# Modulated bidirectional state-space block with pooling, routed experts and final norm

A Trainium2 kernel in raw Bass, and a series of changes to it. Each change is traced through the code, then its result is given.

Raw engine programs run side by side and are ordered only by semaphores: `sp` streams weights, `pe` multiplies and transposes, `act` and `dve` evacuate PSUM and do the pointwise work, and `pool` does window sums and indirect DMAs. After normalisation, convolution, state scans and routing, each token is scattered into two slots of `slot_token`, in tiles of 128 slots that each use one expert. A loop of `k_tiles` trips then gathers the next tile's rows of `h2_dram` into `xg` (tile 0's are gathered ahead of it), turns them, forms the current tile's gate and up products in `psb[0]` and `psb[1]`, and forms down products in `psb[6]` and `psb[7]`. `act` and `dve` each copy one half into `yo`, and `act` stores it to `slot_out`. Finally `pool` gathers each token's two expert rows into `ygb`, and the result is normalised and written to `y_out`.

## The inputs

The reference program's inputs, by name, type and shape:

~~~text
x_prompt: float32 [1, 128, 1024]
x_sample: float32 [1, 512, 1024]
state_ssm: float32 [1, 1, 2, 16, 64, 128]
c: float32 [1, 1024]
c_ctx: float32 [1024]
w_ada: float32 [1, 1024, 6144]
b_ada: float32 [1, 6144]
norm1_w: float32 [1, 1024]
w_in: float32 [1, 1024, 3616]
conv_w: float32 [1, 4, 1536]
conv_b: float32 [1, 1536]
dt_bias: float32 [1, 2, 16]
a_log: float32 [1, 2, 16]
d_skip: float32 [1, 2, 16]
ssd_norm_w: float32 [1, 1024]
pool_w: float32 [1, 4, 256, 256]
pool_scale: float32 [1, 1024]
w_out: float32 [1, 2048, 1024]
norm2_w: float32 [1, 1024]
w_router: float32 [1024, 16]
router_bias: float32 [16]
w_gate: float32 [1, 16, 1024, 512]
w_up: float32 [1, 16, 1024, 512]
w_down: float32 [1, 16, 512, 1024]
final_norm_w: float32 [1024]
~~~

## The kernel

This version passes the check below. Parts that the changes do not touch are left out, as marked.

~~~python
from contextlib import ExitStack
import numpy as np
import concourse.bass as bass
import concourse.mybir as mybir
from concourse.alu_op_type import AluOpType as ALU
F32 = mybir.dt.float32
BF16 = mybir.dt.bfloat16
I32 = mybir.dt.int32
ACT = mybir.ActivationFunctionType
AX_X = mybir.AxisListType.X
P = 128
D = 1024
KT = D // P
CTX, LAT = 128, 512
TOK = CTX + LAT
NJ = TOK // P
GRID_W = 64
ROWS = LAT // GRID_W
H, HD, N = 16, 64, 128
HG = H // 2
E, EG, EPG = 16, 4, 4
FF = 512
FT = FF // P
CONVF = 12
WINDOWS = (2, 4, 8, 16)
EPS = 1e-6
BIG = 1e30
MAX_TILES = 26
SLOTS = MAX_TILES * P
RING = 3
CHUNK = 4096
C_ID, C_TRIF, C_TRIB, C_ONES = 0, 128, 256, 384
C_P16, C_P4, C_ITEM, C_STEP, C_TOKEN = 512, 528, 532, 560, 564
C_ALL = 572
B_STRICT, B_MASK, B_STACK, B_ALL = 0, 128, 384, 416
XDD_ORDER = ((0, 0), (1, 0), (0, 1), (1, 4), (0, 2), (1, 3), (0, 3), (1, 2))
V_ADA, V_N1, V_N2, V_CW, V_CB, V_PS, V_SN, V_C = 0, 96, 112, 128, 176, 188, 196, 204
V_ALL = 220
R_RB, R_DTB, R_ALOG, R_DSK = 0, 16, 48, 80
R_ALL = 112
INV_ALL = 4 * TOK
class Steps:
    def __init__(self, eng, sem):
        self.eng, self.sem, self.n = eng, sem, 0
    def __call__(self, ins):
        self.n += 1
        ins.then_inc(self.sem, 1)
        self.eng.wait_ge(self.sem, self.n)
def trunk_kernel(nc, consts, bconsts, vecs, rows, inv, fnorm, x, states0, w_ring, w_dt, w_pool, w_router,
                 w_exp, y_out, s_out):
    ctx = ExitStack()
    with ctx:
        def sb(name, shape, dt=F32):
            return ctx.enter_context(nc.sbuf_tensor(name, shape, dt))
        def sem(name):
            return ctx.enter_context(nc.semaphore(name))
        ada_rows = nc.dram_tensor("ada_rows", [4, 2, D], F32).ap()
        h2_dram = nc.dram_tensor("h2_dram", [TOK, D], F32).ap()
        slot_token = nc.dram_tensor("slot_token", [SLOTS, 1], I32).ap()
        slot_out = nc.dram_tensor("slot_out", [SLOTS - P, D], F32).ap()
        ring = sb("ring", [P, RING, CHUNK])
        ex = sb("ex", [P, 12288])
        zs = sb("zs", [P, NJ, D])
        xs = sb("xs", [P, NJ, D])
        bcT = sb("bcT", [P, 4, TOK])
        btok = sb("btok", [P, NJ, 2 * N])
        gT = sb("gT", [P, NJ, 2, P])
        uT = sb("uT", [P, KT, TOK])
        hT = sb("hT", [P, KT, TOK])
        cst = sb("cst", [P, C_ALL])
        vec = sb("vec", [P, V_ALL])
        row = sb("row", [P, R_ALL])
# ... lines 73 to 80 left out
        stat = sb("stat", [P, 16])
        eps_col = sb("eps_col", [P, 1])
        dts = sb("dts", [P, 8, NJ * 32])
        ada_s = sb("ada_s", [P, 64])[:, :]
# ... lines 85 to 94 left out
        XP = 131 + 515
# ... lines 96 to 98 left out
        PB = 3900
# ... lines 100 to 109 left out
        hf = hT[:, :, :].rearrange("p k t -> p (k t)")
        uf = uT[:, :, :].rearrange("p k t -> p (k t)")
        bf_ = bcT[:, :, :].rearrange("p f t -> p (f t)")
        btf = btok[:, :, :].rearrange("p j n -> p (j n)")
        bcst = hf[:, 0:B_ALL]
        tabT = [bf_[0:96, d * 320:(d + 1) * 320].bitcast(BF16) for d in range(2)]
        yt = [bf_[:, 640:1152], ex[:, 11776:12288]]
        wbufs = [ex[:, 10240 + i * 512:10240 + (i + 1) * 512].rearrange("p (q t) -> p q t", q=4) for i in range(3)]
        sout = [hf[:, d * D:(d + 1) * D] for d in range(2)]
        split_r = [hf[0:32, 2048:2048 + TOK], hf[0:32, 2700:2700 + TOK]]
        mid = hf[0:32, 3400:3720].bitcast(BF16)
        adaT = hf[0:64, 3800:3928]
        junk_x = uf[:, 0:D]
        junk_y = btf[:, 0:D]
        junk_z = hf[:, 4 * D:5 * D]
        zero_i = uf[:, D:D + MAX_TILES].bitcast(I32)
        zero_f = uf[:, 2 * D:3 * D]
        MASK4 = maskb[:, :, :].unsqueeze(1).to_broadcast([P, 2, 2, P])
        def wbuf(i):
            return wbufs[i % 3]
        psb = [ctx.enter_context(nc.psum_tensor(f"bank{i}", [P, 512], F32)) for i in range(8)]
        s_const = sem("constants_loaded")
        s_x = sem("x_loaded")
        s_ring = [sem(f"ring_{i}_loaded") for i in range(RING)]
        s_used = sem("ring_chunks_used")
        s_wdt = sem("dt_weights_loaded")
        s_inv = sem("inverse_counts_loaded")
        s_pw = sem("pool_weights_loaded")
        s_st0 = sem("initial_states_loaded")
        s_cast = sem("constants_cast")
        s_rs = sem("inverse_rms_ready")
        s_dve = sem("dve_steps")
# ... lines 142 to 196 left out
        s_h2 = sem("h2_ready")
        s_h2s = [sem(f"h2_stored_{i}") for i in range(2)]
        s_h2t = sem("h2_transposed")
        s_h2T = sem("h2_feature_major")
        s_lg = sem("logits_ready")
        s_wr = sem("router_weights_loaded")
        s_lm = sem("logits_shifted")
        s_le = sem("logits_exponentiated")
        s_oh = sem("choices_ready")
        s_rk = sem("ranks_ready")
        s_rt = sem("routing_ready")
        s_zero = sem("slot_tokens_cleared")
        s_sc = sem("slot_tokens_scattered")
        s_w_in = [sem(f"expert_chunk_{c}_loaded") for c in range(6)]
        s_idx = sem("slot_tokens_loaded")
        s_xg = sem("tokens_gathered")
        s_begun = sem("gathers_begun")
        s_xtp = sem("gathered_transposed")
        s_xgT = sem("gathered_feature_major")
        s_gu = sem("gate_up_products")
        s_sg = sem("gates_activated")
        s_ac = sem("expert_activations")
        s_dn = sem("down_products")
        s_yo = sem("expert_outputs_copied")
        s_yst = sem("expert_outputs_stored")
        s_yg = [sem(f"expert_rows_gathered_{i}") for i in range(2)]
        s_fin = sem("final_sum_ready")
        s_fss = sem("final_squares_summed")
        s_fo = sem("final_output_ready")
        s_ost = [sem(f"outputs_stored_{i}") for i in range(2)]
# ... lines 227 to 241 left out
        yo = hf[:, 3072:3072 + D]
        g2row = uf[:, 0:2 * D].rearrange("p (c d) -> p c d", c=2)
        fnrow = uf[:, 2 * D:3 * D]
        fout = [uf[:, 3 * D + i * D:3 * D + (i + 1) * D] for i in range(2)]
        ygb = zf
        ri = sb("ri", [P, 64], I32)
# ... lines 248 to 253 left out
        NCH = 23
        @block.sync
        def _(sp):
            sp.dma_start(cst[:], consts).then_inc(s_const, 16)
            sp.dma_start(bcst, bconsts).then_inc(s_const, 16)
            sp.dma_start(vec[:], vecs).then_inc(s_const, 16)
            sp.dma_start(row[:], rows.to_broadcast([P, R_ALL])).then_inc(s_const, 16)
            for j in range(NJ):
                sp.dma_start(xt[:, j, :], x[j * P:(j + 1) * P, :]).then_inc(s_x, 16)
            for n in range(NCH):
                if n >= RING:
                    sp.wait_ge(s_used, n - RING + 1)
                sp.dma_start(ring[:, n % RING, :], w_ring[n]).then_inc(s_ring[n % RING], 16)
                if n == 3:
                    sp.dma_start(wdt, w_dt).then_inc(s_wdt, 16)
                if n == 6:
                    sp.wait_ge(s_hs, KT)
                    sp.wait_ge(s_hc, KT)
                    sp.dma_start(invb, inv.to_broadcast([P, INV_ALL])).then_inc(s_inv, 16)
            sp.wait_ge(s_dg, NJ * HG)
            sp.wait_ge(s_yc, 2 * NJ)
            sp.wait_ge(s_off, 2 * (NJ - 1))
            for c in range(6):
                sp.dma_start(ex[:, c * 2048:(c + 1) * 2048], w_exp[0, c]).then_inc(s_w_in[c], 16)
            sp.wait_ge(s_rt, 1)
            k_tiles = sp.value_load(ri[0:1, 60:61], min_val=16, max_val=25)
            with sp.Fori(1, k_tiles) as i:
                e = sp.value_load(ri[0:1, bass.ds(i, 1)], min_val=0, max_val=E - 1)
                for c in range(6):
                    if c < FT:
                        sp.wait_ge(s_gu, i * FT + (c + 1 - FT))
                    else:
                        sp.wait_ge(s_dn, i * 2 + (c - FT + 1 - 2))
                    sp.dma_start(ex[:, c * 2048:(c + 1) * 2048], w_exp[e, c]).then_inc(s_w_in[c], 16)
            for j in range(NJ):
                sp.wait_ge(s_fo, j + 1)
                sp.dma_start(y_out[j * P:(j + 1) * P, :], fout[j % 2]).then_inc(s_ost[j % 2], 16)
            sp.wait_ge(s_ost[0], 48)
            sp.wait_ge(s_ost[1], 32)
            sp.wait_ge(s_sout, 32)
        @block.tensor
        def _(pe):
            pe.wait_ge(s_silc, 1)
            pe.wait_ge(s_const, 64)
            def ada_chunk(n, m0):
                pe.wait_ge(s_ring[n % RING], 16 * (n // RING + 1))
                w = ring[:, n % RING, :].rearrange("p (k c) -> p k c", k=KT)
                for m in range(4):
                    for k in range(KT):
                        mm = pe.matmul(psb[0][:, 2 * (m0 + m):2 * (m0 + m) + 2], w[:, k, m * P:(m + 1) * P],
                                       silc[:, 2 * k:2 * k + 2], start=(k == 0), stop=(k == KT - 1))
                mm.then_inc(s_used, 1)
# ... lines 306 to 309 left out
            for k in range(KT):
# ... lines 311 to 314 left out
                for j in range(NJ):
                    o = psb[q + 1][:, 0:P] if j == 0 else psb[q][:, (j - 1) * P:j * P]
                    mm = pe.transpose(o, xt[:, j, k * P:(k + 1) * P], ident)
                mm.then_inc(s_xtr, 1)
# ... lines 319 to 326 left out
            def turn_conv(t):
                f = t if t < 2 else t + 2
                pe.wait_ge(s_cs, f + 1)
                if t >= 1:
                    pe.wait_ge(s_tok, t)
                src = bcT[:, t, :] if t < 2 else xsT[t % 2]
                for j in range(NJ):
                    o = psb[1][:, 0:P] if j == 0 else psb[0][:, (j - 1) * P:j * P]
                    mm = pe.transpose(o, src[:, j * P:(j + 1) * P], ident)
                mm.then_inc(s_ttr, 1)
            for f in range(20):
                n = 4 + f // 4
                pe.wait_ge(s_ring[n % RING], 16 * (n // RING + 1))
                if f >= 3:
                    pe.wait_ge(s_pad if f - 3 < CONVF else s_vr, f - 2 if f - 3 < CONVF else f - 2 - CONVF)
                w = ring[:, n % RING, :].rearrange("p (k c) -> p k c", k=KT)
                q = 2 + 2 * (f % 3)
# ... lines 344 to 348 left out
                if f % 4 == 3:
                    pe.wait_ge(s_fm, f + 1)
                    pe.sem_inc(s_used, 1)
                if f == 1:
                    pe.wait_ge(s_a, 1)
# ... lines 354 to 364 left out
            for half_ in range(2):
# ... lines 366 to 368 left out
                for j in range(NJ):
                    i = half_ * NJ + j
                    if i < 6:
                        pe.wait_ge(s_vr, 8)
                    else:
                        pe.wait_ge(s_zs, i - 5)
                    for k in range(KT):
# ... lines 376 to 398 left out
            for d, tri in ((0, trif), (1, trib)):
                q = 2 + 2 * d
                for j in range(NJ):
                    o = psb[q + 1][0:32, 0:P] if j == 0 else psb[q][0:32, (j - 1) * P:j * P]
                    mm = pe.matmul(o, a_[:, j * 32:(j + 1) * 32], tri, start=True, stop=True)
                mm.then_inc(s_tab, 1)
            for j in range(NJ):
                for g in range(2):
                    i = 2 * j + g
                    o = psb[6 + i // 4][:, (i % 4) * P:(i % 4 + 1) * P] if i < 8 else \
                        psb[1][:, (i % 4) * P:(i % 4 + 1) * P]
                    mm = pe.matmul(o, bcT[:, g, j * P:(j + 1) * P], bcT[:, 2 + g, j * P:(j + 1) * P],
# ... lines 411 to 416 left out
            for n, (d, j) in enumerate(XDD_ORDER):
                pe.wait_ge(s_xdd, n + 1)
                if j == 0:
                    for i in range(8):
                        mm = pe.matmul(psb[2 + 2 * d + i // 4][:, (i % 4) * P:(i % 4 + 1) * P],
                                       xdd[:, n % 2, i * P:(i + 1) * P],
                                       btok[:, 0, (i // 4) * N:(i // 4 + 1) * N], start=True, stop=True)
                else:
                    if n == 3:
                        pe.wait_ge(s_adc, 1)
# ... lines 427 to 435 left out
            def exponents(i):
                j, hh = i // HG, 2 * (i % HG)
                o = psb[4 + i % 3]
                if i >= 3:
                    pe.wait_ge(s_ex, i - 2)
                pe.matmul(o[:, :], idb[:, :], MASK4, start=True, stop=False, skip_group_check=True)
                for q in range(4):
                    h, d = hh + q // 2, q % 2
                    c = d * H + h
                    mm = pe.matmul(o[:, q * P:(q + 1) * P], stackb[:, c:c + 1].to_broadcast([96, P]),
                                   tabT[d][:, j * P:(j + 1) * P], start=False, stop=True,
                                   skip_group_check=True)
                mm.then_inc(s_e, 1)
# ... lines 449 to 463 left out
            def from_states(jg):
                j, g = jg // 2, jg % 2
                if jg >= 3:
                    pe.wait_ge(s_yc, jg)
                for d in range(2):
                    si = j - 1 if d == 0 else 4 + j - 1
                    mm = pe.matmul(psb[2 + d][:, :], bcT[:, 2 + g, j * P:(j + 1) * P],
                                   st[:, si, g * 512:(g + 1) * 512], start=True, stop=True)
                mm.then_inc(s_off, 1)
            def turn_y(j):
                pe.wait_ge(s_yn, j + 1)
                for hf_ in range(2):
                    if 2 * j + hf_ >= 1:
                        pe.wait_ge(s_yT, 2 * j + hf_)
                    for q in range(4):
                        k = 4 * hf_ + q
                        mm = pe.transpose(psb[7][:, q * P:(q + 1) * P], zs[:, j, k * P:(k + 1) * P], ident)
                    mm.then_inc(s_ytr, 1)
            NS = NJ * HG
# ... lines 483 to 495 left out
            for hf_ in range(2):
                for c in range(2):
# ... lines 498 to 500 left out
                    for j in range(NJ):
                        b = (5 * hf_ + j) % 8
                        if hf_ == 1 and c == 0 and j >= 3:
                            pe.wait_ge(s_x1, j - 2)
                        src = hT if c == 0 else uT
                        for k in range(KT):
                            mm = pe.matmul(psb[b][:, :], src[:, k, j * P:(j + 1) * P], w[:, k, :],
# ... lines 508 to 527 left out
            for j in range(NJ):
                for i in range(j + 1):
                    pe.matmul(psb[5][:, j * E:(j + 1) * E], strictb[:, :] if i == j else onesb[:, :],
                              onehotb[:, i * E:(i + 1) * E], start=(i == 0), stop=(i == j))
            for i in range(NJ):
# ... lines 533 to 535 left out
            pe.wait_ge(s_rt, 1)
            k_tiles = pe.value_load(ri[0:1, 60:61], min_val=16, max_val=25)
            def turn_tokens():
                for k in range(KT):
                    mm = pe.transpose(psb[2 + k // 4][:, (k % 4) * P:(k % 4 + 1) * P],
                                      xg[:, k * P:(k + 1) * P], ident)
                mm.then_inc(s_xtp, 1)
            pe.wait_ge(s_xg, 16)
            turn_tokens()
            with pe.Fori(0, k_tiles) as i:
                pe.wait_ge(s_xgT, i * 2 + 2)
                for c in range(FT):
                    pe.wait_ge(s_w_in[c], i * 16 + 16)
                    pe.wait_ge(s_ac, i * FT + (c + 1))
                    w = ex[:, c * 2048:(c + 1) * 2048].rearrange("p (a k f) -> p a k f", a=2, k=KT)
                    for a in range(2):
                        for k in range(KT):
                            mm = pe.matmul(psb[c % 2][:, a * P:(a + 1) * P], w[:, a, k, :], xgT[:, k, :],
                                           start=(k == 0), stop=(k == KT - 1))
                    mm.then_inc(s_gu, 1)
                pe.wait_ge(s_xg, i * 16 + 32)
                turn_tokens()
                pe.wait_ge(s_ac, i * FT + (FT + 2))
                pe.wait_ge(s_yo, i * 2)
                for c in range(2):
                    pe.wait_ge(s_w_in[FT + c], i * 16 + 16)
                    w = ex[:, (FT + c) * 2048:(FT + c + 1) * 2048].rearrange("p (k d) -> p k d", k=2)
                    for k in range(2):
                        for hf_ in range(2):
                            mm = pe.matmul(psb[6 + hf_][:, :], aT[:, 2 * c + k, :],
                                           w[:, k, hf_ * 512:(hf_ + 1) * 512],
                                           start=(c == 0 and k == 0), stop=(c == 1 and k == 1),
                                           skip_group_check=True)
                    mm.then_inc(s_dn, 1)
        @block.scalar
        def _(act):
            def inverse_rms(col, n=1):
                r = stat[:, col:col + n]
                act.activation(r, r, ACT.Ln, scale=1.0 / D, bias=eps_col[:, :]).then_inc(s_rs, 1)
                rs_steps[0] += 2
                act.wait_ge(s_rs, rs_steps[0] - 1)
                act.activation(r, r, ACT.Exp, scale=-0.5).then_inc(s_rs, 1)
            rs_steps = [0]
            act.wait_ge(s_const, 64)
            act.activation(silc[:, :], vec[:, V_C:V_C + 16], ACT.Silu).then_inc(s_silc, 1)
            act.activation(nega[:, :], row[:, R_ALOG:R_ALOG + 32], ACT.Exp).then_inc(s_soft, 1)
            for j in range(NJ):
                act.wait_ge(s_x, 16 * NJ)
                act.activation(junk_x, xt[:, j, :], ACT.Square, accum_out=stat[:, j:j + 1]).then_inc(s_ss, 1)
                act.wait_ge(s_ss, j + 1)
            act.wait_ge(s_cast, 1)
            inverse_rms(0, NJ)
            act.wait_ge(s_mod, 1)
            act.wait_ge(s_cast, 1)
            for k in range(KT):
                act.wait_ge(s_xtr, k + 1)
                act.activation(hT[:, k, CTX:TOK], psb[2 + 2 * (k % 3)][:, :], ACT.Identity,
                               bias=modB[:, 2 * k + 1:2 * k + 2], scale=modA[:, 2 * k + 1:2 * k + 2]).then_inc(s_hs, 1)
            act.wait_ge(s_soft, 2)
            act.activation(sc1, sc0, ACT.Exp, scale=-1.0).then_inc(s_soft, 1)
            act.wait_ge(s_soft, 4)
            act.activation(ncum, etot, ACT.Ln).then_inc(s_soft, 1)
            def silu_conv(f):
                act.wait_ge(s_conv, f + 1)
                t = f if f < 2 else f - 2
                dst = bcT[:, f, :] if f < 4 else xsT[t % 2]
                if f >= 6:
                    act.wait_ge(s_ttr, t - 1)
                act.activation(dst[:, 0:CTX], cacc[f % 2][:, 0:CTX], ACT.Silu, bias=vec[:, V_CB + f:V_CB + f + 1])
                act.activation(dst[:, CTX:TOK], cacc[f % 2][:, 131:643], ACT.Silu,
                               bias=vec[:, V_CB + f:V_CB + f + 1]).then_inc(s_cs, 1)
            act.wait_ge(s_cast, 2)
            for f in range(20):
                act.wait_ge(s_fm, f + 1)
                q = 2 + 2 * (f % 3)
                if f < CONVF:
# ... lines 612 to 614 left out
                    act.activation(xpad[f % 2][:, 132:132 + LAT], psb[q][:, :], ACT.Copy).then_inc(s_pad, 1)
                else:
                    g = f - CONVF
                    if g >= 2:
# ... lines 619 to 656 left out
            def exps(i):
                j, hh = i // HG, 2 * (i % HG)
                act.wait_ge(s_e, i + 1)
                if i >= 3:
                    act.wait_ge(s_dg, i - 2)
                for q in range(4):
                    c = j * 32 + (q % 2) * H + hh + q // 2
                    mm = act.activation(wbuf(i)[:, q, :], psb[4 + i % 3][:, q * P:(q + 1) * P], ACT.Exp,
                                        bias=ncum[:, c:c + 1])
                mm.then_inc(s_ex, 1)
            def square_y(j):
                act.wait_ge(s_yc, 2 * (j + 1))
                act.activation(junk_y, zs[:, j, :], ACT.Square, accum_out=stat[:, 5 + j:6 + j]).then_inc(s_ys, 1)
                act.wait_ge(s_ys, j + 1)
                inverse_rms(5 + j)
            def copy_y(j):
                if j == 0:
                    act.wait_ge(s_sout, 32)
                    act.wait_ge(s_ads, 16)
                for hf_ in range(2):
                    act.wait_ge(s_ytr, 2 * j + hf_ + 1)
                    for q in range(4):
                        k = 4 * hf_ + q
                        mm = act.activation(hT[:, k, j * P:(j + 1) * P], psb[7][:, q * P:(q + 1) * P],
                                            ACT.Copy, scale=vec[:, V_SN + k:V_SN + k + 1])
                    mm.then_inc(s_yT, 1)
            for i in range(NJ * HG):
# ... lines 684 to 701 left out
            def copy_h2(j):
                act.wait_ge(s_h2t, j + 1)
                if j >= 1:
                    act.wait_ge(s_lg, j)
                act.activation(h2T[:, 0:4, :], psb[2][:, :].rearrange("p (k t) -> p k t", k=4),
                               ACT.Copy).then_inc(s_h2T, 1)
                act.dma_start(h2_dram[j * P:(j + 1) * P, :], h2bufs[j % 2]).then_inc(s_h2s[j % 2], 16)
            for j in range(NJ):
                act.wait_ge(s_x1, NJ + j + 1)
                act.activation(junk_z, x1[:, j, :], ACT.Square, accum_out=stat[:, 10 + j:11 + j]).then_inc(s_x1s, 1)
                act.wait_ge(s_x1s, j + 1)
                inverse_rms(10 + j)
                if j >= 1:
                    copy_h2(j - 1)
# ... lines 716 to 718 left out
            act.wait_ge(s_rt, 1)
            k_tiles = act.value_load(ri[0:1, 60:61], min_val=16, max_val=25)
            def copy_tokens(n):
                act.wait_ge(s_xtp, n)
                act.activation(xgT[:, 0:4, :], psb[2][:, :].rearrange("p (k t) -> p k t", k=4),
                               ACT.Copy).then_inc(s_xgT, 1)
            copy_tokens(1)
            with act.Fori(0, k_tiles) as i:
                for c in range(FT):
                    act.wait_ge(s_gu, i * FT + (c + 1))
                    act.wait_ge(s_ac, i * FT + (c + 1))
                    act.activation(sg[c % 2], psb[c % 2][:, 0:P], ACT.Silu).then_inc(s_sg, 1)
                copy_tokens(i + 2)
                act.wait_ge(s_dn, i * 2 + 2)
                act.wait_ge(s_yst, i * 16)
                act.activation(yo[:, 0:512], psb[6][:, :], ACT.Copy).then_inc(s_yo, 1)
                act.wait_ge(s_yo, i * 2 + 2)
                act.dma_start(slot_out[bass.ds(i * P, P), :], yo).then_inc(s_yst, 16)
            act.wait_ge(s_yst, k_tiles * 16)
            for j in range(NJ):
                act.wait_ge(s_fin, j + 1)
                act.activation(junk_z, x1[:, j, :], ACT.Square, accum_out=stat[:, j:j + 1]).then_inc(s_fss, 1)
                act.wait_ge(s_fss, j + 1)
                inverse_rms(j)
        @block.gpsimd
        def _(pool):
            step = Steps(pool, s_pool)
            pool.wait_ge(s_const, 64)
            pool.tensor_copy(idb[:, :], ident)
            pool.tensor_copy(maskb[:, :, :], bcst[:, B_MASK:B_MASK + 256].rearrange("p (a b) -> p a b", a=2))
            pool.tensor_copy(strictb[:, :], bcst[:, B_STRICT:B_STRICT + P])
            pool.tensor_copy(onesb[:, :], ones)
            pool.tensor_copy(stackb[:, :], bcst[0:96, B_STACK:B_STACK + 32])
            pool.memset(zero_i, 0)
            pool.memset(zero_f, 0.0)
            pool.memset(eps_col[:, :], EPS)
            pool.tensor_tensor(dsum[:, :], row[:, R_DSK:R_DSK + H], row[:, R_DSK + H:R_DSK + 2 * H],
                               ALU.add).then_inc(s_cast, 1)
            pool.wait_ge(s_cast, 1)
            pool.dma_start(slot_token.rearrange("(p c) o -> p (c o)", p=P), zero_i).then_inc(s_zero, 16)
            for t in range(E, MAX_TILES - 1):
                pool.dma_start(slot_out[t * P:(t + 1) * P, :], zero_f).then_inc(s_zero, 16)
            pool.wait_ge(s_hs, KT)
            pool.wait_ge(s_hc, KT)
            pool.memset(xpad[0], 0.0)
            pool.memset(xpad[1], 0.0).then_inc(s_cast, 1)
            pool.wait_ge(s_zero, 16 * (MAX_TILES - E))
            pool.wait_ge(s_inv, 16)
            iv = [(invb[:, g * TOK:g * TOK + CTX], invb[:, g * TOK + CTX:(g + 1) * TOK]) for g in range(4)]
            for f in range(8):
                g = f // 2
                w = WINDOWS[g]
                lw = g + 1
                v = vraw[f % 2]
                pool.wait_ge(s_vr, f + 1)
                L = CTX + w - 1
                step(pool.memset(pa[:, 0:L], 0.0))
                step(pool.tensor_copy(pa[:, w // 2:w // 2 + CTX], v[:, 0:CTX]))
                src, dst = pa, pb_
                for q in range(lw):
                    L -= 1 << q
                    step(pool.tensor_tensor(dst[:, 0:L], src[:, 0:L], src[:, (1 << q):(1 << q) + L], ALU.add))
                    src, dst = dst, (pc if dst is pb_ else pb_)
                step(pool.tensor_tensor(dst[:, 0:CTX], src[:, 0:CTX], iv[g][0], ALU.mult))
                step(pool.tensor_tensor(uT[:, f, 0:CTX], dst[:, 0:CTX], v[:, 0:CTX], ALU.subtract))
                L = GRID_W + w - 1
                def grid(b, n, ww=None):
                    ww = ww or L0
                    return b[:, 0:n * ww].rearrange("p (r c) -> p r c", r=n)
# ... lines 788 to 792 left out
                for q in range(lw):
                    L -= 1 << q
                    s3, d3 = grid(src, ROWS), grid(dst, ROWS)
                    step(pool.tensor_tensor(d3[:, :, 0:L], s3[:, :, 0:L], s3[:, :, (1 << q):(1 << q) + L], ALU.add))
                    src, dst = dst, (pc if dst is pb_ else pb_)
                col = grid(src, ROWS)[:, :, 0:GRID_W]
                if w // 2 >= ROWS:
                    n = ROWS // 2
                    s3 = col
                    while n:
                        d3 = grid(dst, n, GRID_W)
                        step(pool.tensor_tensor(d3, s3[:, 0:n, :], s3[:, n:2 * n, :], ALU.add))
                        s3 = d3
                        src, dst = dst, (pc if dst is pb_ else pb_)
                        n //= 2
                    total = s3.to_broadcast([P, ROWS, GRID_W])
                else:
                    n = ROWS + w - 1
                    step(pool.memset(pa[:, 0:n * GRID_W], 0.0))
                    step(pool.tensor_copy(grid(pa, n, GRID_W)[:, w // 2:w // 2 + ROWS, :], col))
                    src, dst = pa, pb_
                    for q in range(lw):
                        n -= 1 << q
                        s1, d1 = src[:, 0:(n + (1 << q)) * GRID_W], dst[:, 0:n * GRID_W]
                        step(pool.tensor_tensor(d1, s1[:, 0:n * GRID_W], s1[:, (1 << q) * GRID_W:], ALU.add))
                        src, dst = dst, (pc if dst is pb_ else pb_)
                    total = grid(src, ROWS, GRID_W)
                m3 = grid(dst, ROWS, GRID_W)
# ... lines 821 to 824 left out
            pool.dma_start(gT_pw, w_pool.rearrange("p (g k m) -> p g k m", g=4, k=2)).then_inc(s_pw, 16)
            pool.wait_ge(s_tok, 10)
            for d in range(2):
                pool.dma_start(st[:, 0 if d == 0 else 7, :], states0[d]).then_inc(s_st0, 16)
            pool.wait_ge(s_rt, 1)
            for a in range(2):
                for j in range(NJ):
                    c = a * NJ + j
                    pool.indirect_dma_start(slot_token, bass.IndirectOffsetOnAxis(ap=ri[:, 40 + c:41 + c], axis=0),
                                            ri[:, 32 + j:33 + j], None, bounds_check=SLOTS - 1,
                                            oob_is_err=False).then_inc(s_sc, 16)
            pool.wait_ge(s_sc, 160)
            k_tiles = pool.value_load(ri[0:1, 60:61], min_val=16, max_val=25)
            def gather(i, before):
                if before is not None:
                    pool.wait_ge(s_xg, before * 16 + 16)
                pool.dma_start(idx[:, 0:1], slot_token[bass.ds(i * P, P), :] if before is not None
                               else slot_token[0:P, :]).then_inc(s_idx, 16)
                pool.wait_ge(s_idx, 16 if before is None else before * 16 + 32)
                if before is not None:
                    pool.wait_ge(s_xtp, before + 1)
                pool.wait_ge(s_h2s[0], 48)
                pool.wait_ge(s_h2s[1], 32)
                pool.sem_inc(s_begun, 1)
                pool.indirect_dma_start(xg, None, h2_dram,
                                        bass.IndirectOffsetOnAxis(ap=idx[:, 0:1], axis=0),
                                        bounds_check=TOK - 1, oob_is_err=False).then_inc(s_xg, 16)
            gather(0, None)
            with pool.Fori(0, k_tiles) as i:
                gather(i + 1, i)
            pool.wait_ge(s_yst, k_tiles * 16)
            pool.sem_inc(s_begun, 1)
            pool.wait_ge(s_zero, 16 * (MAX_TILES - E))
            for j in range(NJ):
                if j >= 2:
                    pool.wait_ge(s_fin, j - 1)
                for a in range(2):
                    n = 2 * j + a
                    pool.indirect_dma_start(ygb[:, (n % 4) * D:(n % 4 + 1) * D], None, slot_out,
                                            bass.IndirectOffsetOnAxis(ap=ri[:, 40 + a * NJ + j:41 + a * NJ + j], axis=0),
                                            bounds_check=SLOTS - P - 1, oob_is_err=False).then_inc(s_yg[j % 2], 16)
        @block.vector
        def _(dve):
            step = Steps(dve, s_dve)
            tt, ts, stt = dve.tensor_tensor, dve.tensor_scalar, dve.scalar_tensor_tensor
            dve.wait_ge(s_const, 64)
            dve.wait_ge(s_rs, 2 * (1))
            for j in range(NJ):
                ts(xt[:, j, :], xt[:, j, :], stat[:, j:j + 1], None, ALU.mult).then_inc(s_xn, 1)
            dve.wait_ge(s_used, 4)
            tt(modB[:, :], psb[0][:, 0:16], vec[:, V_ADA:V_ADA + 16], ALU.add)
            step(tt(modA[:, :], psb[0][:, 16:32], vec[:, V_ADA + 16:V_ADA + 32], ALU.add))
            stt(modA[:, :], modA[:, :], 1.0, vec[:, V_N1:V_N1 + 16], ALU.add, ALU.mult).then_inc(s_mod, 1)
# ... lines 878 to 907 left out
            def token_major(t):
                dve.wait_ge(s_ttr, t + 1)
                dst = btok[:, :, t * N:(t + 1) * N] if t < 2 else xs[:, :, (t - 2) * P:(t - 1) * P]
                dve.tensor_copy(dst[:, 0, :], psb[1][:, 0:P])
                dve.tensor_copy(dst[:, 1:NJ, :], psb[0][:, :].rearrange("p (j n) -> p j n", n=P)).then_inc(s_tok, 1)
            for f in range(CONVF):
# ... lines 914 to 916 left out
                for q in range(4):
                    wq = vec[:, V_CW + 4 * f + q:V_CW + 4 * f + q + 1]
                    if q == 0:
                        step(ts(cacc[f % 2], xpad[f % 2][:, 0:643], wq, None, ALU.mult))
                    else:
                        ins = stt(cacc[f % 2], xpad[f % 2][:, q:q + 643], wq, cacc[f % 2], ALU.mult, ALU.add)
                        if q < 3:
                            step(ins)
                        else:
                            ins.then_inc(s_conv, 1)
                if f == 4:
# ... lines 928 to 934 left out
            def adav(m):
                return psb[0][:, 2 * m:2 * m + 16].rearrange("p (k c) -> p k c", c=2), \
                    vec[:, V_ADA + 2 * m:V_ADA + 2 * m + 16].rearrange("p (k c) -> p k c", c=2)
# ... lines 938 to 961 left out
            dve.wait_ge(s_st0, 32)
            def heads(ap):
                return ap.rearrange("p (h d) -> p h d", d=HD)
            def state(n):
                d, j = XDD_ORDER[n]
# ... lines 967 to 969 left out
                b = (6, 0)[n % 2]
                si = j - 1 if d == 0 else 4 + j - 1
                so = si + 1 if d == 0 else si - 1
                c = j * 32 + d * H
                step(tt(heads(st[:, so, :]), heads(st[:, si, :]),
# ... lines 975 to 988 left out
            def x_dt(j):
                if j >= 1:
                    dve.wait_ge(s_dg, j * HG)
                for d in range(2):
                    c = j * 32 + d * H
                    ins = tt(heads(xdt[:, d, :]), heads(xs[:, j, :]),
                             dt_[:, c:c + H].unsqueeze(2).to_broadcast([P, H, HD]), ALU.mult)
                ins.then_inc(s_xdt, 1)
            def decay_scores(i):
                j, hh = i // HG, 2 * (i % HG)
                dve.wait_ge(s_ex, i + 1)
                if i == 0:
                    dve.wait_ge(s_gs, 3)
                tt(wbuf(i)[:, :, :], wbuf(i)[:, :, :],
                   gT[:, j, hh // HG, :].unsqueeze(1).to_broadcast([P, 4, P]), ALU.mult).then_inc(s_w, 1)
            def combine(jg):
                j, g = jg // 2, jg % 2
                cols = slice(g * 512, (g + 1) * 512)
                c = j * 32 + g * HG
                def per_head(ap):
                    return ap.unsqueeze(2).to_broadcast([P, HG, HD])
                step(tt(heads(yt[0]), heads(xs[:, j, cols]), per_head(dsum[:, g * HG:(g + 1) * HG]), ALU.mult))
                if j:
# ... lines 1012 to 1020 left out
            def norm_y(j):
                dve.wait_ge(s_rs, 2 * (2 + j))
                r = stat[:, 5 + j:6 + j]
                ts(zs[:, j, :], zs[:, j, :], r, None, ALU.mult).then_inc(s_yn, 1)
# ... lines 1025 to 1048 left out
            for j in range(NJ):
# ... lines 1050 to 1052 left out
                if j >= 2:
                    dve.wait_ge(s_h2s[j % 2], 16 * (j // 2))
                    dve.wait_ge(s_h2t, j - 1)
                step(stt(h2bufs[j % 2], x1[:, j, :], r, a2row[:, cd, :], ALU.mult, ALU.mult))
# ... lines 1057 to 1063 left out
            def new(*shape):
                n = int(np.prod(shape))
                at[0] += n
                v = rw[:, at[0] - n:at[0]]
                return v if len(shape) == 1 else v.rearrange("p (a b) -> p a b", b=shape[1])
            def je(ap):
                return ap.rearrange("p (j e) -> p j e", j=NJ)
            def over(ap, n):
                return ap.unsqueeze(2).to_broadcast([P, ap.shape[1], n])
            def across(ap, n):
                return ap.unsqueeze(1).to_broadcast([P, n, ap.shape[1]])
            def largest(out, in_):
                step(dve.tensor_reduce(out, in_, AX_X, ALU.max))
            def total(out, in_):
                step(dve.tensor_reduce(out, in_, AX_X, ALU.add))
# ... lines 1079 to 1147 left out
            def copy_tokens(n):
                dve.wait_ge(s_xtp, n)
                dve.tensor_copy(xgT[:, 4:8, :], psb[3][:, :].rearrange("p (k t) -> p k t", k=4)).then_inc(s_xgT, 1)
            copy_tokens(1)
            with dve.Fori(0, k_tiles) as i:
                dve.wait_ge(s_dn, i * 2)
                for c in range(FT):
                    dve.wait_ge(s_sg, i * FT + (c + 1))
                    tt(aT[:, c, :], sg[c % 2], psb[c % 2][:, P:2 * P], ALU.mult).then_inc(s_ac, 1)
                copy_tokens(i + 2)
                dve.wait_ge(s_dn, i * 2 + 2)
                dve.wait_ge(s_yst, i * 16)
                dve.tensor_copy(yo[:, 512:1024], psb[7][:, :]).then_inc(s_yo, 1)
            dve.wait_ge(s_fn, 16)
            for j in range(NJ):
                cd = min(j, 1)
                dve.wait_ge(s_yg[j % 2], 32 * (j // 2 + 1))
                ya = ygb[:, ((2 * j) % 4) * D:((2 * j) % 4 + 1) * D]
                yb = ygb[:, ((2 * j) % 4 + 1) * D:((2 * j) % 4 + 2) * D]
# ... lines 1167 to 1193 left out
    def cols(v, n):
        return np.asarray(v, f).reshape(n, P).T
# ... lines 1196 to 1207 left out
    def count(n, w):
        i = np.arange(n)
        return np.clip(i + w // 2 - 1, 0, n - 1) - np.clip(i - w // 2, 0, n - 1) + 1
# ... lines 1211 to 1213 left out
    def chunk(w, c0):
        return w[:, c0:c0 + 512].reshape(KT, P, 512).transpose(1, 0, 2).reshape(P, CHUNK)
# ... lines 1216 to 1234 left out
_OUTS = {"y_out": (TOK, D), "s_out": (2, D, N)}
def kernel(**inputs):
# ... lines 1237 to 1241 left out
    aps = {k: nc.dram_tensor(k, v.shape, mybir.dt.from_np(v.dtype), kind="ExternalInput").ap()
           for k, v in arrays.items()}
    for name, shape in _OUTS.items():
        aps[name] = nc.dram_tensor(name, shape, F32, kind="ExternalOutput").ap()
# ... lines 1246 to 1250 left out
~~~

## The check

Each version is built for the chip and then run in the instruction-level simulator with its race detector on. The run must end, and the outputs must be finite and agree with the reference within bounds. A version can fail by a data race (a PSUM bank conflict among them), a semaphore race, a deadlock, NaN or inf, wrong values, a read of memory that it has not written, or a refusal by the build. The simulator fills memory that was never written with NaN and refuses most reads of bytes that still belong to an earlier tile.

## Change 1, to the kernel above

~~~diff
--- before.py
+++ after.py
@@ -853,8 +853,6 @@
             with pool.Fori(0, k_tiles) as i:
                 gather(i + 1, i)
             pool.wait_ge(s_yst, k_tiles * 16)
-            pool.sem_inc(s_begun, 1)
-            pool.wait_ge(s_zero, 16 * (MAX_TILES - E))
             for j in range(NJ):
                 if j >= 2:
                     pool.wait_ge(s_fin, j - 1)
@@ -862,7 +860,7 @@
                     n = 2 * j + a
                     pool.indirect_dma_start(ygb[:, (n % 4) * D:(n % 4 + 1) * D], None, slot_out,
                                             bass.IndirectOffsetOnAxis(ap=ri[:, 40 + a * NJ + j:41 + a * NJ + j], axis=0),
-                                            bounds_check=SLOTS - P - 1, oob_is_err=False).then_inc(s_yg[j % 2], 16)
+                                            bounds_check=SLOTS - 1, oob_is_err=False).then_inc(s_yg[j % 2], 16)
         @block.vector
         def _(dve):
             step = Steps(dve, s_dve)
~~~

The change removes the `s_begun` increment and the second `s_zero` wait ahead of the final expert-row gathers, and raises their `bounds_check` from `SLOTS - P - 1` to `SLOTS - 1`. Two things are to be checked: whether every index admitted by the new bound lies inside `slot_out` as declared, and whether the earlier `s_zero` wait on `pool` orders the `zero_f` stores before these gathers.

`slot_out` is declared with `SLOTS - P` rows, 26 * 128 - 128 = 3200. The bound `SLOTS - 1` is 3327, so it admits 128 rows, 3200 to 3327, that the tensor does not have. The bound itself touches nothing; the indices do. They are the ten columns of `ri` from 40 on, the same columns that scattered the tokens into `slot_token`. Each tile of 128 slots runs with the one expert `e`, so 640 * 2 = 1280 entries over 16 experts fill fewer than 10 + 16 tiles, as `max_val=25` states. Tiles 0 to 24 end at row 3199, so no index that occurs needs the bound.

`s_zero` receives one store of `zero_i` and nine of `zero_f` (`t` from 16 to 24), 10 * 16 = 160. The wait on `pool` ahead of the window sums asks for `16 * (MAX_TILES - E)`, also 160, so every one of those stores has landed there. The gathers stand later in the same program. The expert rows are covered by `pool.wait_ge(s_yst, k_tiles * 16)`, which stays. No printed line waits on `s_begun`, so the removed increment orders nothing there.

Verdict: it passes the check.

Result: the version passed the check.

## Change 2, to the kernel above

~~~diff
--- before.py
+++ after.py
@@ -729,12 +729,12 @@
                     act.wait_ge(s_ac, i * FT + (c + 1))
                     act.activation(sg[c % 2], psb[c % 2][:, 0:P], ACT.Silu).then_inc(s_sg, 1)
                 copy_tokens(i + 2)
-                act.wait_ge(s_dn, i * 2 + 2)
-                act.wait_ge(s_yst, i * 16)
+                act.wait_ge(s_dn, i * 2 + 4)
+                act.wait_ge(s_yst, i * 16 + 16)
                 act.activation(yo[:, 0:512], psb[6][:, :], ACT.Copy).then_inc(s_yo, 1)
-                act.wait_ge(s_yo, i * 2 + 2)
+                act.wait_ge(s_yo, i * 2 + 4)
                 act.dma_start(slot_out[bass.ds(i * P, P), :], yo).then_inc(s_yst, 16)
-            act.wait_ge(s_yst, k_tiles * 16)
+            act.wait_ge(s_yst, k_tiles * 16 + 16)
             for j in range(NJ):
                 act.wait_ge(s_fin, j + 1)
                 act.activation(junk_z, x1[:, j, :], ACT.Square, accum_out=stat[:, j:j + 1]).then_inc(s_fss, 1)
~~~

The change raises the scalar engine's waits around the `yo` copy and store by one tile's worth on `s_dn`, `s_yst` and `s_yo`, and the `s_yst` wait after the loop likewise. Two things are to be checked: whether `s_dn` can reach `i * 2 + 4` before `yo` is copied for tile `i`, and whether `s_yst` can reach each new count from stores already issued.

`pe` adds 2 to `s_dn` per tile, so tile 0's down products bring it to 2. At `i` = 0 the new wait asks for 4, which needs tile 1's. `act` reaches it after four `sg` writes and `copy_tokens(i + 2)`, and activates no gate of tile 1 until it passes, so `s_sg` stays at 4. `dve` finishes tile 0 and stops in tile 1 at `dve.wait_ge(s_sg, i * FT + (c + 1))`, which asks for 5. The bounds on `s_ac` run two ahead of the multiplies (`FT + 2` for four of them), so tile 0 leaves it at 6. `pe` passes chunks 0 and 1 of tile 1 and parks at chunk 2, where `pe.wait_ge(s_ac, i * FT + (c + 1))` asks for 7. Tile 1's down products lie behind that, so `s_dn` stays at 2 and the circle is closed.

`s_yst` grows by 16 per store of `yo`, and store 0 stands behind a wait for 16. That wait is unreachable too, as is `k_tiles * 16 + 16` after `k_tiles` stores. `act` meets the `s_dn` wait first, one line earlier.

Verdict: it deadlocks.

Result: the version deadlocked.

~~~text
DeadlockException: Deadlock detected!
simulate(): machine quiescent with 41 timeline(s) still parked — deadlock:
  core 0 I-2250: parked on DeviceAcquire { device: Engine { engine: PE, component: WAIT_STAGE }, role: OTHER, parts: DeviceParts { mask: 65535, mode: 0 } }
  core 0 I-2250: parked on SemWait { wait: SyncWait { sync_type: semaphore, id: 195, ant_name: Some("expert_activations"), wait_mode: sem_ge_reg, wait_value: None, wait_reg: Some("PE_tmp_2247") }, receive_overhead_ns: 29 }
  core 0 I-2251: parked on DeviceAcquire { device: Engine { engine: PE, component: WAIT_STAGE }, role: OTHER, parts: DeviceParts { mask: 65535, mode: 0 } }
  core 0 I-2252: parked on DeviceAcquire { device: Engine { engine: PE, component: WAIT_STAGE }, role: OTHER, parts: DeviceParts { mask: 65535, mode: 0 } }
[cut]
~~~

## Change 3, to the kernel above

~~~diff
--- before.py
+++ after.py
@@ -556,7 +556,7 @@
                 pe.wait_ge(s_xg, i * 16 + 32)
                 turn_tokens()
                 pe.wait_ge(s_ac, i * FT + (FT + 2))
-                pe.wait_ge(s_yo, i * 2)
+                pe.wait_ge(s_yo, i * 2 + 2)
                 for c in range(2):
                     pe.wait_ge(s_w_in[FT + c], i * 16 + 16)
                     w = ex[:, (FT + c) * 2048:(FT + c + 1) * 2048].rearrange("p (k d) -> p k d", k=2)
~~~

The change raises the tensor engine's wait before the down products of tile `i` from `i * 2` to `i * 2 + 2` on `s_yo`. Two things are to be checked: whether the copies of `psb[6]` and `psb[7]` for earlier tiles have finished before the matmuls overwrite them, and whether `s_yo` can reach the new count without the `s_dn` increments that follow the wait.

Each tile adds 2 to `s_yo`: one from `act` with the copy of `psb[6]`, one from `dve` with the copy of `psb[7]`. The old count `i * 2` is met when both copies of tiles 0 to `i` - 1 are finished, which is what the matmuls of tile `i` need before they overwrite the banks. `i * 2 + 2` contains that condition, so the banks are protected.

The other two increments it asks for are those of tile `i` itself. At `i` = 0, `pe` stands at `pe.wait_ge(s_yo, i * 2 + 2)` with `s_yo` at 0 and 2 required. `act` would add one, but only after `act.wait_ge(s_dn, i * 2 + 2)`, and `dve` would add the other only after its own `dve.wait_ge(s_dn, i * 2 + 2)`. Both ask for 2 while `s_dn` is 0. The two increments of `s_dn` are `mm.then_inc(s_dn, 1)` at `c` = 0 and `c` = 1, in the loop directly behind the wait where `pe` stands. `pe` waits for `act` and `dve`, and both wait for `pe`, in the first tile.

Verdict: it deadlocks.

Result: the version deadlocked.

~~~text
DeadlockException: Deadlock detected!
simulate(): machine quiescent with 5 timeline(s) still parked — deadlock:
  Core 0: PE waits for ACT, ACT waits for PE.
  The program has branches, so an instruction said to be still to come may never run.
  Core 0: PE is stuck at I-2301 (EventSemaphore, just before kernel.py:565): expert_outputs_copied (Sem197) is 0 and must be >= 2. ACT I-2979 (Activation, kernel.py:734) would add 1, but comes 1 instruction after I-2977, where ACT is stuck; 1 more instruction would add to it.
  Core 0: ACT is stuck at I-2977 (RegisterAlu, just before kernel.py:734): down_products (Sem196) is 0 and must be >= 2. PE I-2305 (Matmult, kernel.py:565) would add 1, but comes 4 instructions after I-2301, where PE is stuck; 1 more instruction would add to it.
[cut]
~~~

## Change 4, to the kernel above

~~~diff
--- before.py
+++ after.py
@@ -210,7 +210,6 @@
         s_w_in = [sem(f"expert_chunk_{c}_loaded") for c in range(6)]
         s_idx = sem("slot_tokens_loaded")
         s_xg = sem("tokens_gathered")
-        s_begun = sem("gathers_begun")
         s_xtp = sem("gathered_transposed")
         s_xgT = sem("gathered_feature_major")
         s_gu = sem("gate_up_products")
@@ -834,6 +833,8 @@
                                             ri[:, 32 + j:33 + j], None, bounds_check=SLOTS - 1,
                                             oob_is_err=False).then_inc(s_sc, 16)
             pool.wait_ge(s_sc, 160)
+            pool.wait_ge(s_h2s[0], 48)
+            pool.wait_ge(s_h2s[1], 32)
             k_tiles = pool.value_load(ri[0:1, 60:61], min_val=16, max_val=25)
             def gather(i, before):
                 if before is not None:
@@ -843,9 +844,6 @@
                 pool.wait_ge(s_idx, 16 if before is None else before * 16 + 32)
                 if before is not None:
                     pool.wait_ge(s_xtp, before + 1)
-                pool.wait_ge(s_h2s[0], 48)
-                pool.wait_ge(s_h2s[1], 32)
-                pool.sem_inc(s_begun, 1)
                 pool.indirect_dma_start(xg, None, h2_dram,
                                         bass.IndirectOffsetOnAxis(ap=idx[:, 0:1], axis=0),
                                         bounds_check=TOK - 1, oob_is_err=False).then_inc(s_xg, 16)
@@ -853,8 +851,6 @@
             with pool.Fori(0, k_tiles) as i:
                 gather(i + 1, i)
             pool.wait_ge(s_yst, k_tiles * 16)
-            pool.sem_inc(s_begun, 1)
-            pool.wait_ge(s_zero, 16 * (MAX_TILES - E))
             for j in range(NJ):
                 if j >= 2:
                     pool.wait_ge(s_fin, j - 1)
~~~

The change moves the two `s_h2s` waits from `gather` to a point ahead of the first gather, deletes `s_begun`, and drops the `s_zero` wait before the final gathers. Two things are to be checked: whether the hoisted waits order every `h2_dram` store before every token gather, and whether the earlier `s_zero` wait on `pool` orders the `slot_out` zero stores before the final gathers.

`copy_h2` stores tile `j` of `h2_dram` and adds 16 to `s_h2s[j % 2]`. With five tiles, `j` = 0, 2, 4 bring the first semaphore to 48 and `j` = 1, 3 bring the second to 32. The hoisted waits ask for exactly these totals, so all five stores have landed when they pass; the Trainium skill's page "DMA: Bandwidth & Descriptors" states that the full increment means the data is there. `gather(0, None)` and every trip of the loop follow on `pool`, and the counts do not fall again. The waits now also precede the first load of `idx`, but `copy_h2` waits only on `s_h2t` and `s_lg`, and that load adds only to `s_idx`, so nothing it awaits has been moved behind it.

`s_zero` gets 16 from the `zero_i` store and 9 * 16 from the `zero_f` stores, 160 in all. `pool.wait_ge(s_zero, 16 * (MAX_TILES - E))` before the window sums asks for 160, on the queue that later issues the final gathers. The expert rows remain ordered by `pool.wait_ge(s_yst, k_tiles * 16)`. The bound of those gathers is unchanged. No printed line waits on `s_begun`.

Verdict: it passes the check.

Result: the version passed the check.
